# A change to a kernel

A Trainium2 kernel in raw Bass. Each change is traced through the code before it is run; then its result is given, and at the end why.

## The inputs

From the reference program:

~~~python
D_MODEL = 1024
BATCH = 1
SEQ = 256
DEPTH = 2
A_HEADS = 4
A_KEY_DIM = 128
A_VAL_DIM = 128
A_KEY_WIDTH = A_HEADS * A_KEY_DIM
A_WIDTH = A_HEADS * A_VAL_DIM
HGRN_CHUNK = 64
B_WIDTH = D_MODEL - A_WIDTH
B_BLOCKS = 8
B_BLOCK_DIM = B_WIDTH // B_BLOCKS
B_CONV = 4
RG_C = 8.0
C_HEADS = 16
C_HEAD_DIM = D_MODEL // C_HEADS
Q_BLOCK = 128
D_FF = 2816
FFN_CONV = 3
EPS = 1e-6
N_EVEN = (DEPTH + 1) // 2
N_ODD = DEPTH // 2
EVEN_SIZES = (A_KEY_WIDTH, A_KEY_WIDTH, A_WIDTH, A_WIDTH, B_WIDTH, B_WIDTH)
EVEN_IN = sum(EVEN_SIZES)
ODD_SIZES = (D_MODEL, D_MODEL, D_MODEL, C_HEADS)
ODD_IN = sum(ODD_SIZES)
N_MIXERS = 2
N_EVEN_2 = (DEPTH + 1) // 2
N_ODD_2 = DEPTH // 2
MLA_HEADS = 16
QK_NOPE = 64
QK_ROPE = 32
V_DIM = 64
Q_LORA = 384
KV_LORA = 256
MLA_IN = Q_LORA + KV_LORA + QK_ROPE
ROPE_THETA = 10000.0
NEG_INF = -1e30
S5_GROUP = 16
S5_GROUPS = D_MODEL // S5_GROUP
S5_STATE = 64
DT_MIN = 0.001
DT_MAX = 0.1
N_EXPERTS = 8
TOP_K = 2
D_FF_EXPERT = 3584
def setup_inputs(seed=0):
    out = dict(first_inputs(seed))
    for name, value in second_inputs(seed + 1).items():
        if name != "x":
            out[name + "_2"] = value
    return out
def setup_inputs(seed=0):
    import zlib
    import numpy as np
    out = dict(_drawn_inputs(seed))
    spreads = {}
    factors = {'hgrn_lb_logits': 4.924,
     'rg_ba': 8.0,
     'rg_bx': 8.0,
     'ffn_conv_b': 3.364,
     'mix_norm_2': 2.893,
     'mla_q_norm_2': 8.0,
     'mla_kv_norm_2': 5.224,
     's5_lambda_re_2': 64.0,
     's5_lambda_im_2': 26.824,
     's5_log_dt_2': 39.2,
     's5_b_re_2': 59.384,
     's5_b_im_2': 50.248,
     's5_c_re_2': 29.936,
     's5_c_im_2': 51.24,
     'ffn_norm_2': 3.825}
    for name, (base, spread) in spreads.items():
        noise = np.random.default_rng([zlib.crc32(name.encode()), seed]).standard_normal(out[name].shape)
        drawn = base * np.exp(spread * noise) if base else spread * noise
        out[name] = __import__('jax').numpy.asarray(drawn.astype(out[name].dtype))
    for name, factor in factors.items():
        out[name] = (out[name] * factor).astype(out[name].dtype)
    return out
~~~

## The kernel

This version passes the check below. Parts that the changes do not touch are left out, as marked.

~~~python
from contextlib import ExitStack
import numpy as np
import concourse.bass as bass
from concourse import mybir
P = 128
T = 256
D = 1024
KD = D // P
HEADS = 16
HD = D // HEADS
ROPE = 32
EPS = 1e-6
# ... lines 13 to 32 left out
CAP = 96
# ... lines 34 to 40 left out
TURN_B = float(np.float32(np.floor((2 * np.pi - TURN_A) * 2.0**21) / 2.0**21))
TURN_C = float(np.float32(2 * np.pi - TURN_A - TURN_B))
INV_TURN = float(np.float32(1 / (2 * np.pi)))
# ... lines 44 to 80 left out
NORMS = [("n0", 8), ("n1", 8), ("n2", 8), ("n3", 8), ("n4", 8), ("n5", 8), ("n6", 8), ("n7", 8),
         ("m0", 8), ("mq", 3), ("mkv", 2), ("m1", 8), ("m2", 8), ("m3", 8), ("mf", 8)]
# ... lines 83 to 87 left out
PRE = ("n0", "n2", "n4", "n6", "m0", "mq", "mkv", "m1", "m2", "m3", "mf")
# ... lines 89 to 97 left out
X_VERSION = {"n0": 1, "n2": 2, "n4": 3, "n6": 4, "m0": 5, "m1": 6, "m2": 7, "m3": 8, "mf": 9}
# ... lines 99 to 122 left out
    def wait(self, n=None):
        self.eng.wait_ge(self.sem, self.n if n is None else n)
def build_program(nc, a):
    ctx = ExitStack()
    with ctx:
# ... lines 128 to 150 left out
        tiny = sb("tiny", [P, 24, 8])
        idx = sb("idx", [P, 2, 8], mybir.dt.uint32)
        col = sb("col", [P, 26])
        crowded = sb("crowded", [P, 1], mybir.dt.int32)
# ... lines 155 to 160 left out
        before = cst[:, CST["before"]:CST["before"] + P]
# ... lines 162 to 166 left out
        ps = ctx.enter_context(nc.psum_tensor("ps", [P, 8, 512], F32))
# ... lines 168 to 183 left out
        def y_sum(d):
            return ps[:, d // 5, d % 5 * CAP:d % 5 * CAP + CAP]
# ... lines 186 to 194 left out
        x_ready = sem("x_ready")
        h_ready = sem("h_ready")
# ... lines 197 to 211 left out
        acc_ready = sem("acc_ready")
# ... lines 213 to 263 left out
        ye = part(18, 4)[0:CAP]
        pick = part(22)[:, 0:2 * CAP].rearrange("p (g n) -> p g n", g=2)
        weighted = part(17)[:, 0:2 * CAP].rearrange("p (g n) -> p g n", g=2)
        place = part(23)[0:CAP]
# ... lines 268 to 278 left out
        (LMAX, LD0, LD1, LD2, LSUM, LREC, LB, OML, SPA, SPE, SPL, SPM, SP4, SP8, LG0, LG1, MX0, MX1,
         IX0, IX1, CB0, CB1, GA, GB) = range(24)
        scale_of = {"fox": 1.0, "mla": float(np.float32((HD + ROPE) ** -0.5))}
# ... lines 282 to 286 left out
        def _(sp):
# ... lines 288 to 293 left out
            for name in STREAM:
# ... lines 295 to 307 left out
                if name == "ffn2":
                    sp.wait_ge(x_ready, 6 * KD)
# ... lines 310 to 354 left out
        def _(act):
# ... lines 356 to 367 left out
            def pre_norm(name):
                squares(name, xT, x_ready, (X_VERSION[name] - 1) * KD)
# ... lines 370 to 538 left out
            def s5_parameters(k):
# ... lines 540 to 547 left out
                act.activation(s5p[:, COS], s5p[:, ABS], ACT.Sin, scale=-1.0,
                               bias=float(np.pi / 2)).then_inc(s5["trig"], 1)
            def mla():
# ... lines 551 to 560 left out
                act.activation(cos, mag_, ACT.Sin, scale=-1.0, bias=float(np.pi / 2)
# ... lines 562 to 573 left out
            def s5_mixer():
# ... lines 575 to 582 left out
                def sincos(q):
# ... lines 584 to 588 left out
                    act.activation(scs[q % 2], scs[q % 2], ACT.Sin, scale=-TWO_PI_SAFE,
                                   bias=float(np.pi / 2)).then_inc(s5["sincos"], 1)
# ... lines 591 to 608 left out
            def experts_gathered():
                with act.Fori(0, EXPERTS * FE_TILES // 4) as i:
                    for j in range(4):
                        n = i * 4 + (FT0["moe"] + j)
                        act.wait_ge(up_ready, 2 * n + 1)
                        act.activation(gbuf[j][:, 0:CAP], pair(j, 0)[:, 0:CAP], ACT.Silu
                                       ).then_inc(gate_act, 1)
            def experts():
                act.wait_ge(mo["flag"], 1)
                with act.If(act.value_load(crowded[0:1, 0:1], min_val=0, max_val=1) == 1):
# ... lines 619 to 629 left out
            def router():
                squares("m3", xT, x_ready, (X_VERSION["m3"] - 1) * KD)
# ... lines 632 to 642 left out
            def final_norm():
                act.activation(stat[:, 0, 0:1], ones[:, 0:1], ACT.Sqrt)
                for c in range(KD):
                    act.wait_ge(x_ready, (X_VERSION["mf"] - 1) * KD + c + 1)
# ... lines 647 to 688 left out
        def _(pe):
# ... lines 690 to 1035 left out
                                  skip_group_check=True)
                    pe.wait_ge(sq_ready, SQ0["m3"] + c + 1)
                    for g in range(2):
                        m = pe.matmul(ps[:, 2, 16 + g:17 + g], sq[:, c, g * P:(g + 1) * P],
                                      ones[:, 0:1], start=False, stop=c == KD - 1,
                                      skip_group_check=True)
                    if c == 4:
                        pe.wait_ge(mo["htaken"], 2)
                    for g in range(2):
                        m = pe.transpose(turned_chunk(g, c), yT[:, c, g * P:(g + 1) * P], ident)
                    if c % 4 == 3:
                        m.then_inc(mo["hturned"], 1)
                pe.wait_ge(mo["sel"], 2)
                both = sel[:].rearrange("p g n -> p (g n)")
                pe.matmul(ps[:, 3, 0:16], before, both, start=True, stop=False,
                          skip_group_check=True)
                for k in (8, 16):
                    pe.matmul(ps[:, 3, k:k + 8], ones[:, :], sel[:, 0], start=False, stop=k == 8,
                              skip_group_check=True)
                pe.matmul(ps[:, 3, 16:24], ones[:, :], sel[:, 1], start=False, stop=True,
                          skip_group_check=True).then_inc(mo["pos"], 1)
            def final_norm():
                for c in range(KD):
                    pe.wait_ge(sq_ready, SQ0["mf"] + c + 1)
                    for g in range(2):
                        m = pe.matmul(ps[:, 4, g:g + 1], sq[:, c, g * P:(g + 1) * P], ones[:, 0:1],
                                      start=c == g == 0, stop=c == KD - 1, skip_group_check=True)
                    if c == KD - 1:
                        m.then_inc(fin["sums"], 1)
                    pe.wait_ge(h_ready, H0["mf"] + c + 1)
                    for g in range(2):
                        m = pe.transpose(out_chunk(g, c), hT[:, c, g * P:(g + 1) * P], ident)
                    if c % 4 == 3:
                        m.then_inc(out_turned, 1)
            def half_slot(f, e):
                h = f % HALVES
                pe.wait_ge(moe_loaded[h], e * (16 * FE_TILES // HALVES) + 16 * (f // HALVES + 1))
                return slots[h // 2][:, h % 2 * HALF:(h % 2 + 1) * HALF]
            def experts_dense():
                for e in range(EXPERTS):
                    for g in range(2):
                        m = pe.matmul(acc(e)[:, g * P:(g + 1) * P],
                                      tiny[:, CB0 + g, e:e + 1].to_broadcast([P, P]), ident,
                                      start=True, stop=True, skip_group_check=True)
                    if e % 2:
                        m.then_inc(rt["spread"], 1)
                pe.wait_ge(rt["taken"], 4)
                pe.wait_ge(rt["diag"], 2)
                for c in range(KD):
                    for g in range(2):
                        m = pe.matmul(ps[:, 4 + c // 2, c % 2 * T + g * P:c % 2 * T + (g + 1) * P],
                                      vtok[:, g, c * P:(c + 1) * P], mixd[g], start=True, stop=True,
                                      skip_group_check=True)
                    if c % 2:
                        m.then_inc(rt["hturned"], 1)
                pe.wait_ge(rt["taken"], 8)
                for b in range(4):
                    pe.matmul(ps[:, b, 0:1], ident, mask[:, 0:1], start=True, stop=False,
                              skip_group_check=True)
                with pe.Fori(0, EXPERTS) as e:
                    def up(f):
                        w = half_slot(f, e)
                        for k in range(2):
                            for c in range(KD):
                                o = (k * KD + c) * P
                                m = pe.matmul(pair(f, k), w[:, o:o + P], hT[:, c], start=c == 0,
                                              stop=c == KD - 1, skip_group_check=True)
                            m.then_inc(up_ready, 1)
                    def down(f):
                        h = f % HALVES
                        pe.wait_ge(hid_ready, e * FE_TILES + (FT0["moe"] + f + 1))
                        for d in range(KD):
                            o = h % 2 * HALF + (2 * KD + d) * P
                            m = pe.matmul(acc(d), slots[h // 2][:, o:o + P], hid[f % 4],
                                          start=False, stop=False, skip_group_check=True)
                        m.then_inc(moe_free, 1)
                    up(0)
                    for f in range(FE_TILES):
                        if f + 1 < FE_TILES:
                            up(f + 1)
                        down(f)
                pe.wait_ge(moe_free, HALVES + EXPERTS * FE_TILES)
                pe.sem_inc(acc_ready, KD)
            def experts_gathered():
                def gather(e, bank0):
                    pe.wait_ge(mo["pick"], 2 * e + 2)
                    for b in range(2):
                        for k in range(4):
                            c = 4 * b + k
                            for g in range(2):
                                for s in range(0, P, STRIP):
                                    m = pe.matmul(ps[s:s + STRIP, bank0 + b, k * CAP:(k + 1) * CAP],
                                                  vtok[:, g, c * P + s:c * P + s + STRIP],
                                                  pick[:, g], start=g == 0, stop=g == 1,
                                                  skip_group_check=True)
                        m.then_inc(mo["gathered"], 1)
                def turn_sums(e):
                    pe.wait_ge(mo["yetaken"], 2 * e + 2)
                    for d in range(KD):
                        m = pe.transpose(ps[0:CAP, 2 + d // 4, d % 4 * P:d % 4 * P + P], ysum[:, d],
                                         ident)
                        if d % 4 == 3:
                            m.then_inc(mo["yturned"], 1)
                def turn_place(e):
                    pe.wait_ge(mo["weighted"], 2 * e + 2)
                    pe.wait_ge(mo["added"], e * KD + 2)
                    for g in range(2):
                        m = pe.transpose(ps[0:CAP, 2, g * P:(g + 1) * P], weighted[:, g], ident)
                    m.then_inc(mo["pturned"], 1)
                def spread(e, d):
                    if d == 0:
                        pe.wait_ge(mo["yeready"], 2 * e + 2)
                        pe.wait_ge(mo["place"], e + 1)
                    pe.wait_ge(mo["added"], e * KD + d + 1)
                    pe.matmul(ps[:, 2 + d % 2, 0:T], ye[:, d * P:(d + 1) * P], place,
                              start=True, stop=True, skip_group_check=True
                              ).then_inc(mo["spread"], 1)
                def up(e, f):
                    w = half_slot(f, e)
                    if f == 0:
                        pe.wait_ge(mo["xready"], 2 * e + 2)
                    for k in range(2):
                        for c in range(KD):
                            for s in range(0, P, STRIP):
                                o = (k * KD + c) * P + s
                                m = pe.matmul(pair(f, k)[s:s + STRIP, 0:CAP],
                                              w[:, o:o + STRIP], xg[e % 2][:, c], start=c == 0,
                                              stop=c == KD - 1, skip_group_check=True)
                        m.then_inc(up_ready, 1)
                def down(e, f):
                    h = f % HALVES
                    pe.wait_ge(hid_ready, e * FE_TILES + FT0["moe"] + f + 1)
                    if f == 0 and e:
                        pe.wait_ge(mo["yetaken"], 2 * e)
                    for d in range(KD):
                        for s in range(0, P, STRIP):
                            o = h % 2 * HALF + (2 * KD + d) * P + s
                            m = pe.matmul(y_sum(d)[s:s + STRIP], slots[h // 2][:, o:o + STRIP],
                                          hid[f % 4][:, 0:CAP], start=f == 0 and d % 5 == 0,
                                          stop=f == FE_TILES - 1, skip_group_check=True)
                    m.then_inc(moe_free, 1)
                gather(0, 4)
                up(0, 0)
                for e in range(EXPERTS):
                    for f in range(FE_TILES):
                        if f + 1 < FE_TILES:
                            up(e, f + 1)
                        elif e + 1 < EXPERTS:
                            up(e + 1, 0)
                        if e and f == SPREAD_AT - 1:
                            turn_sums(e - 1)
                        if e and SPREAD_AT <= f < SPREAD_AT + KD // 2:
                            for d in (2 * (f - SPREAD_AT), 2 * (f - SPREAD_AT) + 1):
                                spread(e - 1, d)
                        if f == PLACE_AT:
                            turn_place(e)
                        if f == GATHER_AT and e + 1 < EXPERTS:
                            pe.wait_ge(mo["place"], e + 1)
                            gather(e + 1, 2)
                        down(e, f)
                turn_sums(EXPERTS - 1)
                pe.wait_ge(mo["yeready"], 2 * EXPERTS)
                for d in range(KD):
                    if d >= 3:
                        pe.wait_ge(x_ready, (X_VERSION["mf"] - 1) * KD + d - 2)
                    pe.matmul(last_spread(d), ye[:, d * P:(d + 1) * P], place, start=True, stop=True,
                              skip_group_check=True).then_inc(mo["spread"], 1)
            def experts():
# ... lines 1204 to 1208 left out
                with pe.If(pe.value_load(crowded[0:1, 0:1], min_val=0, max_val=1) == 0):
# ... lines 1210 to 1222 left out
            pe.wait_ge(x_ready, KD)
# ... lines 1224 to 1242 left out
        def _(dve):
# ... lines 1244 to 1251 left out
            def gain_tile(name, c, gain, i0, dst=hT):
                dve.wait_ge(x_ready, (X_VERSION[name] - 1) * KD + c + 1)
# ... lines 1254 to 1264 left out
            def post_norm(name, i0, src=None, late=None):
                reciprocal(name)
                for c in range(KD + 2 if late else KD + 1):
# ... lines 1268 to 1274 left out
                    if c:
                        dve.wait_ge(y_scaled, Y0[name] + c)
                        dve.tensor_tensor(xT[:, c - 1], xT[:, c - 1], yT[:, c - 1], ALU.add
                                          ).then_inc(x_ready, 1)
# ... lines 1279 to 1516 left out
            def mla():
# ... lines 1518 to 1536 left out
                for c in range(KD):
                    dve.wait_ge(tile_taken, TILE0["mla_o"] + c + 1)
                    dve.tensor_tensor(xT[:, c], xT[:, c], yT[:, c], ALU.add).then_inc(x_ready, 1)
# ... lines 1540 to 1542 left out
            def add_accumulated(no):
                for c in range(KD):
                    dve.wait_ge(acc_ready, no * KD + c // 2 * 2 + 2)
                    dve.tensor_tensor(xT[:, c], xT[:, c], acc(c), ALU.add).then_inc(x_ready, 1)
            def s5_mixer():
                pre_norm("m2", xT, hT, "mix_norm", 8)
                def flat(t):
                    return t.rearrange("p a n -> p (a n)")
                dve.wait_ge(s5["bturned"], 4)
                ur, ui = ps[:, 4:8, 0:T], ps[:, 4:8, T:2 * T]
                for q in range(KD):
                    A, B, C, E, sin_, cos_ = (x[q % 2] for x in (sA, sB, sC, sD, ss, scs))
                    if q >= 2:
                        dve.wait_ge(s5["y"], q - 1)
                    dve.wait_ge(s5["sincos"], 2 * q + 1)
                    dve.wait_ge(s5["bu"], q + 1)
                    dve.tensor_tensor(E, ur, sin_, ALU.mult)
                    own.mark(dve.tensor_tensor(B, ui, sin_, ALU.mult))
                    dve.wait_ge(s5["sincos"], 2 * q + 2)
                    dve.tensor_tensor(C, ui, cos_, ALU.mult).then_inc(s5["turned"], 1)
                    dve.tensor_tensor(A, ur, cos_, ALU.mult).then_inc(s5["rotated"], 1)
                    own.wait()
                    dve.wait_ge(s5["rotated"], q + 1)
                    step(dve.tensor_tensor(flat(A), flat(A), flat(B), ALU.add))
                    for k, (src, dst) in enumerate(((A, B), (C, E))):
                        if k:
                            dve.wait_ge(s5["sums"], q + 1)
                        for j in range(4):
                            own.mark(dve.tensor_tensor_scan(
                                dst[:, j], s5p[:, MAG, 4 * q + j:4 * q + j + 1].to_broadcast([P, T]),
                                src[:, j], 0.0, ALU.mult, ALU.add))
                    if q:
                        skip(q - 1)
                    own.wait()
                    dve.tensor_tensor(flat(A), flat(B), flat(cos_), ALU.mult)
                    own.mark(dve.scalar_tensor_tensor(out=flat(C), in0=flat(E), scalar=-1.0,
                                                      in1=flat(sin_), op0=ALU.mult, op1=ALU.mult))
                    own.wait()
                    dve.scalar_tensor_tensor(out=flat(B), in0=flat(B), scalar=-1.0,
                                             in1=flat(sin_), op0=ALU.mult, op1=ALU.mult)
                    dve.scalar_tensor_tensor(out=flat(E), in0=flat(E), scalar=-1.0,
                                             in1=flat(cos_), op0=ALU.mult, op1=ALU.mult
                                             ).then_inc(s5["state"], 1)
                skip(KD - 1)
                for c in range(KD):
                    dve.wait_ge(tile_taken, TILE0["s5_glu"] + 2 * c + 2)
                    step(dve.tensor_tensor(mixT[:, c], mixT[:, c], sq[:, c], ALU.mult))
                    dve.tensor_tensor(xT[:, c], xT[:, c], mixT[:, c], ALU.add).then_inc(x_ready, 1)
                    gain_tile("m3", c, "ffn_norm", 8, yT)
            def skip(q):
                dve.wait_ge(s5["y"], q + 1)
                dve.scalar_tensor_tensor(out=sq[:, q], in0=proj[:, q], scalar=v("s5_d", q),
                                         in1=ps[:, q % 2, 0:T], op0=ALU.mult, op1=ALU.add
                                         ).then_inc(s5["ysum"], 1)
            def router():
                dve.wait_ge(mo["hturned"], 2)
                ix = tiny[:, IX0:IX0 + 2, :]
                lg = [col[:, 8 + 8 * g:16 + 8 * g] for g in range(2)]
                dve.tensor_copy(col[:, 8:26], ps[:, 2, 0:18]).then_inc(rt["sums"], 1)
                dve.wait_ge(rt["sums"], 1)
                for g in range(2):
                    own.mark(dve.max(tiny[:, MX0 + g, :], lg[g]))
                own.wait()
                for g in range(2):
                    own.mark(dve.max_index(idx[:, g, :], tiny[:, MX0 + g, :], lg[g]))
                own.wait()
                step(dve.tensor_copy(ix, idx[:, :, :]))
                for g in range(2):
                    own.mark(dve.tensor_scalar(tiny[:, LD0 + g, :], iota8, tiny[:, IX0 + g, 1:2], None,
                                               ALU.is_equal))
                own.wait()
                for g in range(2):
                    dve.scalar_tensor_tensor(out=sel[:, g], in0=iota8, scalar=tiny[:, IX0 + g, 0:1],
                                             in1=tiny[:, LD0 + g, :], op0=ALU.is_equal, op1=ALU.add
                                             ).then_inc(mo["sel"], 1)
                dve.wait_ge(rt["root"], 1)
                step(dve.reciprocal(col[:, 2:4], col[:, 0:2]))
                for g in range(2):
                    dve.tensor_scalar(tiny[:, GA, g:g + 1], tiny[:, MX0 + g, 1:2],
                                      tiny[:, MX0 + g, 0:1], col[:, 2 + g:3 + g], ALU.subtract,
                                      ALU.mult).then_inc(rt["diff"], 1)
                dve.wait_ge(mo["sel"], 2)
                dve.wait_ge(mo["pos"], 1)
                own.mark(dve.tensor_reduce(tiny[:, LMAX, 0:1], ps[:, 3, 16:24], AX.X, ALU.max))
                own.mark(dve.scalar_tensor_tensor(
                    out=posm[:].rearrange("p g n -> p (g n)"), in0=ps[:, 3, 0:16], scalar=1.0,
                    in1=sel[:].rearrange("p g n -> p (g n)"), op0=ALU.add, op1=ALU.mult))
                own.wait()
                dve.tensor_scalar(crowded[:, :], tiny[:, LMAX, 0:1], float(CAP), None, ALU.is_gt
                                  ).then_inc(mo["flag"], 1)
                dve.tensor_scalar(posm[:], posm[:], -1.0, None, ALU.add).then_inc(mo["posm"], 2)
                dve.wait_ge(mo["posm"], 2)
                picks(0)
                dve.wait_ge(rt["exp"], 1)
                step(dve.tensor_scalar(tiny[:, GB, 0:2], tiny[:, GA, 0:2], 1.0, None, ALU.add))
                step(dve.reciprocal(tiny[:, GB, 0:2], tiny[:, GB, 0:2]))
                step(dve.tensor_tensor(tiny[:, GA, 0:2], tiny[:, GA, 0:2], tiny[:, GB, 0:2],
                                       ALU.mult))
                for g in range(2):
                    own.mark(dve.tensor_scalar(tiny[:, LG0 + g, :], iota8, tiny[:, IX0 + g, 0:1],
                                               tiny[:, GB, g:g + 1], ALU.is_equal, ALU.mult))
                    own.mark(dve.tensor_scalar(tiny[:, LD0 + g, :], iota8, tiny[:, IX0 + g, 1:2],
                                               tiny[:, GA, g:g + 1], ALU.is_equal, ALU.mult))
                own.wait()
                for g in range(2):
                    dve.tensor_tensor(tiny[:, CB0 + g, :], tiny[:, LG0 + g, :], tiny[:, LD0 + g, :],
                                      ALU.add).then_inc(rt["comb"], 1)
                dve.wait_ge(rt["comb"], 2)
            def picks(e):
                count = cst[:, CST["time"] + T // 2:CST["time"] + T // 2 + CAP]
                for g in range(2):
                    dve.tensor_scalar(pick[:, g], count, posm[:, g, e:e + 1], col[:, 2 + g:3 + g],
                                      ALU.is_equal, ALU.mult).then_inc(mo["pick"], 1)
            def final_norm():
                dve.wait_ge(fin["root"], 1)
                step(dve.reciprocal(col[:, 6:8], col[:, 4:6]))
                dve.sem_inc(fin["rstd"], 1)
                for h in range(2):
                    dve.wait_ge(out_turned, h + 1)
                    dve.tensor_scalar(proj[:, 4 + 2 * h:6 + 2 * h].rearrange("p a n -> p (a n)"),
                                      ps[:, 2 * h + 1, :], col[:, 7:8], None, ALU.mult
                                      ).then_inc(out_taken_dve, 1)
            def experts_gathered():
                count = cst[:, CST["time"] + T // 2:CST["time"] + T // 2 + CAP]
                def take_input(e, bank0):
                    for b in range(2):
                        dve.wait_ge(mo["gathered"], 2 * e + b + 1)
                        dve.tensor_copy(xg[e % 2][:, 4 * b:4 * b + 4],
                                        ps[:, bank0 + b, 0:4 * CAP].rearrange(
                                            "p (a n) -> p a n", a=4)).then_inc(mo["xready"], 1)
                def weights(e):
                    for g in range(2):
                        dve.tensor_scalar(weighted[:, g], count, posm[:, g, e:e + 1],
                                          tiny[:, CB0 + g, e:e + 1], ALU.is_equal, ALU.mult
                                          ).then_inc(mo["weighted"], 1)
                def hidden(e, f):
                    n = e * FE_TILES + FT0["moe"] + f
                    dve.wait_ge(up_ready, 2 * n + 2)
                    dve.wait_ge(gate_act, n + 1)
                    dve.tensor_tensor(hid[f % 4][:, 0:CAP], gbuf[f % 4][:, 0:CAP],
                                      pair(f, 1)[:, 0:CAP], ALU.mult).then_inc(hid_ready, 1)
                def take_sums(e):
                    dve.wait_ge(moe_free, HALVES + (e + 1) * FE_TILES)
                    for d, n in ((0, 5), (5, 3)):
                        dve.tensor_copy(ysum[:, d:d + n], ps[:, d // 5, 0:n * CAP].rearrange(
                            "p (a n) -> p a n", a=n)).then_inc(mo["yetaken"], 1)
                def take_turned(e):
                    for b in range(2):
                        dve.wait_ge(mo["yturned"], 2 * e + b + 1)
                        dve.tensor_copy(ye[:, b * 512:(b + 1) * 512], ps[0:CAP, 2 + b, :]
                                        ).then_inc(mo["yeready"], 1)
                def add(e, d):
                    dve.wait_ge(mo["spread"], e * KD + d + 1)
                    dve.tensor_tensor(xT[:, d], xT[:, d], ps[:, 2 + d % 2, 0:T], ALU.add
                                      ).then_inc(mo["added"], 1)
                take_input(0, 4)
                for e in range(EXPERTS):
                    for f in range(FE_TILES):
                        hidden(e, f)
                        if e and f == SPREAD_AT - 1:
                            take_turned(e - 1)
                        if e and SPREAD_AT <= f < SPREAD_AT + KD // 2:
                            for d in (2 * (f - SPREAD_AT), 2 * (f - SPREAD_AT) + 1):
                                add(e - 1, d)
                        if f == PLACE_AT - 2:
                            if e:
                                dve.wait_ge(mo["pturned"], e)
                            weights(e)
                            if e + 1 < EXPERTS:
                                dve.wait_ge(mo["gathered"], 2 * e + 2)
                                picks(e + 1)
                        if f == PLACE_AT:
                            dve.wait_ge(mo["pturned"], e + 1)
                            dve.tensor_copy(place, ps[0:CAP, 2, 0:T]).then_inc(mo["place"], 1)
# ... lines 1717 to 1720 left out
                for d in range(KD):
                    dve.wait_ge(mo["spread"], (EXPERTS - 1) * KD + d + 1)
                    dve.tensor_tensor(xT[:, d], xT[:, d], last_spread(d), ALU.add
                                      ).then_inc(x_ready, 1)
            def experts():
                dve.sem_inc(mo["added"], 2)
                with dve.If(dve.value_load(crowded[0:1, 0:1], min_val=0, max_val=1) == 1):
# ... lines 1728 to 1736 left out
            own.mark(dve.tensor_tensor(tiny[:, LMAX, 0:4], v("lb_logits", 0, 4), v("lb_logits", 4, 4),
                                       ALU.max))
            own.wait()
            step(dve.tensor_tensor(tiny[:, LMAX, 0:4], tiny[:, LMAX, 0:4], v("lb_logits", 8, 4),
                                   ALU.max))
            for r in range(3):
                dve.tensor_tensor(tiny[:, LD0 + r, 0:4], v("lb_logits", 4 * r, 4),
                                  tiny[:, LMAX, 0:4], ALU.subtract).then_inc(hg["lbdiff"], 1)
# ... lines 1745 to 1759 left out
            for c in range(KD):
                dve.wait_ge(x_turned, c // 2 * 2 + 2)
                dve.tensor_copy(xT[:, c], acc(c)).then_inc(x_ready, 1)
# ... lines 1763 to 1894 left out
~~~

## The check

Each version is built for the chip and then run in the instruction-level simulator with its race detector on. The run must end, and the outputs must be finite and agree with the reference within bounds. A version can fail by a data race, a semaphore race, a deadlock, NaN or inf, wrong values, a read of memory that it has not written, or a refusal by the build. The simulator fills memory that was never written with NaN and refuses most reads of bytes that still belong to an earlier tile.

## Change 1, to the kernel above

~~~diff
--- before.py
+++ after.py
@@ -1628,7 +1628,7 @@
                     out=posm[:].rearrange("p g n -> p (g n)"), in0=ps[:, 3, 0:16], scalar=1.0,
                     in1=sel[:].rearrange("p g n -> p (g n)"), op0=ALU.add, op1=ALU.mult))
                 own.wait()
-                dve.tensor_scalar(crowded[:, :], tiny[:, LMAX, 0:1], float(CAP), None, ALU.is_gt
+                dve.tensor_scalar(crowded[:, :], tiny[:, LMAX, 0:1], 60.0, None, ALU.is_gt
                                   ).then_inc(mo["flag"], 1)
                 dve.tensor_scalar(posm[:], posm[:], -1.0, None, ALU.add).then_inc(mo["posm"], 2)
                 dve.wait_ge(mo["posm"], 2)
~~~

### Trace

1. The diff has one hunk, in the Vector `router`. The second operand of the `ALU.is_gt` that writes `crowded[:, :]` changes from `float(CAP)` = 96.0 to 60.0. The input stays `tiny[:, LMAX, 0:1]`, the output stays int32 [P, 1], and the increment of `mo["flag"]` stays. No buffer, bank, shape or semaphore changes; only the flag's value can.

2. Legality. 60.0 is an fp32 immediate, as 96.0 was, and the Trainium skill's Vector page allows an immediate scalar. The output is still 0 or 1, inside `min_val=0, max_val=1`. Nothing new for the builder.

3. What is LMAX? PE writes `ps[:, 3, 16:24]` as `ones` times `sel[:, 0]`, then adds `ones` times `sel[:, 1]`. Each partition therefore holds the per-expert token count over both groups of 128 tokens. `sel[:, g]` is (iota == first index) + (iota == second index), so each token contributes 2. The total is 256 * 2 = 512 over 8 experts, for a mean of 64. The largest count is therefore at least 64, above 60 for every input. The flag is always 1 now.

4. Who reads the flag? ACT: `wait_ge(mo["flag"], 1)`, then `If(... == 1)`. PE: `If(... == 0)`, with the gathered form on that side and the rest in the left-out lines. Vector: `If(... == 1)`. All three read the same `crowded[0:1, 0:1]`, so could two engines take different arms? All partitions carry the same count, and one write makes the value. The engines agree on the dense arm.

5. Is the flag's purpose broken? The gathered form is limited to CAP = 96 slots: `count` has CAP columns, and `place` has CAP rows. An unsafe change would raise the threshold above 96. Lowering it only sends loads that would have fitted to the dense form, which multiplies all 256 tokens and has no slot limit. No tokens are dropped.

6. Dense PE arm, weight counts. `half_slot(f, e)` waits for `e * (16 * FE_TILES // HALVES) + 16 * (f // HALVES + 1)`, the same function as gathered. `down(f)` increments `moe_free` once per f, as gathered does, so the loader sees EXPERTS * FE_TILES increments either way. Trip e=0, f=0 issues up(0), up(1), down(0); the last trip, e=7, ends with down(FE_TILES - 1) and no further up. `up_ready` gets 2 per f in both forms, and `hid_ready` is awaited at `e * FE_TILES + FT0 + f + 1`. The counts match.

7. Dense accumulation. Before the loop, one matmul per bank b = 0..3 into column 0 uses `start=True`, which clears the bits of the whole 2 KiB bank. Later `down` matmuls with `start=False` overwrite where clear and add thereafter. Column 0 adds onto `mask[:, 0:1]`, which has to be zero; the contents of `mask` are left out. The preceding `rt["taken"] >= 8` covers readers of the staged banks.

8. Left-over router work. `picks(0)` is issued in both arms and its `pick` is simply unused by the dense PE code. The position reads of bank 3 (`tensor_reduce`, `posm`) pass `own.wait()` before the flag is raised, so dense writes to bank 3 behind the flag follow them. Whether `mixd` or the dense scratch aliases `pick` stands in lines left out.

9. Exit from the arm. PE waits for `moe_free` at HALVES + EXPERTS * FE_TILES, then does `pe.sem_inc(acc_ready, KD)`. The wait covers completion of the final down. `add_accumulated` increments `x_ready` 8 times, against 8 in the gathered tail through `last_spread(d)`. `final_norm` waits at (9 - 1) * 8 + c + 1 = 65..72, reached in either arm. The gathered-only semaphores `spread`, `yeready` and `place` have no printed waiter in the dense arm. The Vector preload `sem_inc(mo["added"], 2)` sits before the branch and is harmless.

10. Could `final_norm` transposes overwrite a bank still holding an unread acc(c)? They wait on `h_ready` for `mf`; the producer and its order after the adds are in omitted lines, so this stays unproven but shows no fault.

11. Weighing. The change fixes the branch to the dense fallback, which computes the same mixture in full. The riskiest newly active access is `add_accumulated` reading banks 0 to 3, closed by the `moe_free` wait before `sem_inc(acc_ready, KD)`. The remaining risk is a latent fault in unprinted dense lines. The forecast is a pass, with more PE work.

Verdict before the run: it passes the check (chance of passing: 84 in 100).

### Result

The version failed with a data race.

~~~text
PsumBankConflict: PSUM bank conflict (core 0): PE WRITE(ps) and the earlier DVE READ(ps) both use PSUM bank 0, partitions 0-31, and nothing orders them: the earlier instruction is DVE instruction #1533 and engine PE is only synchronized with DVE instructions through #1532.
Prior Instruction I-19910 : DVE TensorTensor wait:S[acc_ready]>=26 out=[dt.float32@xT_set+256:[[2048, 128], [1, 256]]] in=[dt.float32@xT_set+256:[[2048, 128], [1, 256]], dt.float32@ps_set+256:[[4096, 128], [1, 256]]] op=AluOpType.add  update:S[x_ready]++1
Current Instruction I-17869 :  PE Matmult wait:S[h_ready]>=70 out=[dt.float32@ps_set:[[4096, 128], [1, 128]]] in=[dt.float32@cst_set:[[1032, 128], [1, 128]], dt.float32@hT_set:[[2048, 128], [1, 128]]] start_tensor_calc=True stop_tensor_calc=True is_transpose=True tile_size=(128, 128) tile_position=(0, 0) 
~~~

## Trying a fix

Step 10 asked about this overlap and left it unproven. The current instruction is the PE transpose of `hT` chunk 0 into bank 0, columns 0 to 127, after `h_ready` reaches 70. The prior one is the Vector add of `acc(1)`, bank 0 from column 256, waiting for `acc_ready` at 3 * 8 + 2 = 26. `h_ready` for chunk 0 likely follows only the add of chunk 0, #1532; the add of chunk 1 is #1533. Threshold 60.0, below the mean of 64, makes the dense arm run always and exposes this. `final_norm` reuses banks 0 to 3 (likely 0 and 1 from c = 0), while each bank holds two `acc` chunks. PE must see all eight adds: `x_ready` at 64 + 8 = 72. Waiting after the dense `sem_inc` covers every bank and leaves the gathered form alone.

~~~diff
--- before.py
+++ after.py
@@ -1117,4 +1117,5 @@
                 pe.wait_ge(moe_free, HALVES + EXPERTS * FE_TILES)
                 pe.sem_inc(acc_ready, KD)
+                pe.wait_ge(x_ready, X_VERSION["mf"] * KD)
             def experts_gathered():
                 def gather(e, bank0):
~~~

The new wait is 9 * 8 = 72, the count after the last dense add, so all reads of `acc` in banks 0 to 3 precede every transpose of `final_norm`. The adds need only `acc_ready`, raised just before the wait, so no cycle is visible. The message came after the dense expert loop, which ran without a reported fault. Wrong values from the unprinted dense lines, or a later conflict that this one hid, are the remaining risk, judged small. Chance of passing: 90 in 100.

The patched version passed the check.

The run confirms that waiting for all eight adds removes the conflict, and the check reports no second fault on these inputs; the patched version was not run on a chip. It cures the fault and keeps the threshold of 60.0. It orders more than the fault needs: the bank 4 sums need none of this order, and the transposes of chunks 0 to 3 likely need the adds only up to an `x_ready` of 68. The bank layout rests on left-out lines and is marked likely.

## Why change 1 failed

Before one engine writes a PSUM bank, every earlier access by another engine to that bank in the same 32-partition quadrants must be ordered first, even at disjoint columns. Before the change the gathered arm ran (likely), so `add_accumulated` did not read these banks there. By the Trainium skill's PSUM page, a TensorE write and a VectorE access overlapping in one bank × quadrant raise `PSUM_COLLISION` and can return wrong read data. A chip would be harmed when they overlap (not run).

The trace in hindsight. Step 10 asked the right question and left it as "unproven but shows no fault". Step 11 then closed the access with "the `moe_free` wait before `sem_inc(acc_ready, KD)`". That wait orders PE's down matmuls before Vector's reads; it orders no Vector read before PE's next write.

Of `final_norm`, step 9 checked only that `x_ready` reaches 65..72. Those are waits per tile: 65 is enough at c = 0, while `acc(1)` is read for the add that makes 66. PE's loop waits per tile as well and transposes chunk 0 before it asks for chunk 1.

Bank sharing could be worked out: the dense arm opens banks 0 to 3 for the sums, two chunks to a bank, and Vector's `final_norm` drains `ps[:, 2 * h + 1, :]`, banks 1 and 3, after four chunks each. The output transposes therefore return to the accumulator's banks. Step 3's count, mean 64 above 60, was sound.

To carry over. When a change forces a branch that the inputs did not take before, check its exit: every access that the branch makes to a PSUM bank must be finished before another engine's code after the branch writes that bank in the same 32-partition quadrants, counted per bank and quadrant and not per tile.
